# A change to a kernel

A Trainium2 kernel in raw Bass. Each change is traced through the code before it is run; then its result is given, and at the end why.

## The inputs

From the reference program:

~~~python
D_MODEL = 1024
BATCH = 1
SEQ = 512
DEPTH = 2
CTX_LEN = 256
GRID_W = 64
D_MIX = D_MODEL
W_ATTN = D_MIX // 4
W_FOURIER = D_MIX // 4
W_CONV = D_MIX // 4
W_POOL = D_MIX // 4
HEAD_DIM = 64
N_Q_HEADS = W_ATTN // HEAD_DIM
N_KV_HEADS = 2
Q_PER_KV = N_Q_HEADS // N_KV_HEADS
N_FOURIER_HEADS = 4
FOURIER_HEAD_DIM = W_FOURIER // N_FOURIER_HEADS
CONV_WIDTH = 31
POOL_WINDOWS = (2, 4, 8, 16)
POOL_GROUP = W_POOL // len(POOL_WINDOWS)
D_FF = -(-(8 * D_MODEL) // (3 * 256)) * 256
ROPE_THETA = 10000.0
Q_BLOCK = 128
EPS = 1e-6
ATTN_SCALE = HEAD_DIM ** -0.5
OFF_Q = 0
OFF_K = OFF_Q + N_Q_HEADS * HEAD_DIM
OFF_V = OFF_K + N_KV_HEADS * HEAD_DIM
OFF_F = OFF_V + N_KV_HEADS * HEAD_DIM
OFF_C = OFF_F + W_FOURIER
OFF_P = OFF_C + 2 * W_CONV
D_IN = OFF_P + W_POOL
RET_HEADS = 8
RET_DK = 64
RET_DV = 128
RET_CHUNK = 128
CONV_W = 1024
CONV_K = 3
MLA_HEADS = 8
MLA_NOPE = 128
MLA_ROPE = 64
MLA_DV = 128
Q_LORA = 384
KV_LORA = 256
ATTN_BLOCK = 128
ROPE_BASE = 10000.0
def setup_inputs(seed=0):
    out = dict(first_inputs(seed))
    for name, value in second_inputs(seed + 1).items():
        if name != "x":
            out[name + "_2"] = value
    return out
def setup_inputs(seed=0):
    import zlib
    import numpy as np
    out = dict(_drawn_inputs(seed))
    spreads = {}
    factors = {'g_norm1': 3.294,
     'q_norm_g': 8.0,
     'k_norm_g': 8.0,
     'conv_dw_b': 4.54,
     'conv_ln_g': 6.771,
     'conv_ln_b': 6.039,
     'pool_scale': 5.072,
     'post_norm_2': 3.716,
     'even_conv_b_2': 30.727,
     'ret_gn_2': 6.412,
     'q_a_norm_2': 8.0,
     'kv_a_norm_2': 4.925}
    for name, (base, spread) in spreads.items():
        noise = np.random.default_rng([zlib.crc32(name.encode()), seed]).standard_normal(out[name].shape)
        drawn = base * np.exp(spread * noise) if base else spread * noise
        out[name] = __import__('jax').numpy.asarray(drawn.astype(out[name].dtype))
    for name, factor in factors.items():
        out[name] = (out[name] * factor).astype(out[name].dtype)
    return out
~~~

## The kernel

This version passes the check below. Parts that the changes do not touch are left out, as marked.

~~~python
from contextlib import ExitStack
import numpy as np
import concourse.bass as bass
from concourse import mybir
F32 = mybir.dt.float32
F32R = mybir.dt.float32r
BF16 = mybir.dt.bfloat16
I32 = mybir.dt.int32
ALU = mybir.AluOpType
ACT = mybir.ActivationFunctionType
AX = mybir.AxisListType
P = 128
NX, NC = 512, 256
NT = NX + NC
# ... lines 15 to 17 left out
HN = 384
EPS = 1e-6
RING = 4
SBUF_END = 229312
# ... lines 22 to 33 left out
        self.name, self.kc, self.n, self.j0, self.at = name, kc, n, j0, at
# ... lines 35 to 49 left out
GEMM = {g.name: g for g in GEMMS}
# ... lines 51 to 70 left out
    bank, rank, b, used = [], [], 1, [0, 0]
# ... lines 72 to 117 left out
        before = mod_before(k)
# ... lines 119 to 133 left out
TWO_FIRST = ("win0", "fin00", "win1", "fin10", "eqk", "oin")
# ... lines 135 to 161 left out
        at += w
    return at
NPAR = _par_layout()
# ... lines 165 to 171 stand in the diff
    return at
NCON = _con_layout()
def wait(eng, sem, value):
    if value > 0:
        eng.wait_ge(sem, value)
# ... lines 177 to 223 left out
QK_ORDER = (0, 4, 1, 5, 2, 6, 3, 7)
# ... lines 225 to 228 left out
OPS, _at = {}, 0
for _name, _n in (("win0", 8), ("mix0", mix_ops(0)), ("fin00", 8), ("win1", 8), ("mix1", mix_ops(1)),
                  ("fin10", 8), ("eqk", 8), ("eg", 8), ("econv", 8), ("oin", 8), ("latent", 5), ("attn", 8), ("end", 0)):
    OPS[_name] = _at
    _at += _n
def build_program(nc, d):
    stack = ExitStack()
    with stack:
# ... lines 237 to 244 left out
        X = sb("resid", DC * NT)[:, :].rearrange("p (c t) -> p c t", c=DC)
        scratch_hi = top[0]
        XH = sb("operand_hi", DC * NT, F32R)[:, :].rearrange("p (c t) -> p c t", c=DC)
        scratch_lo = top[0]
        XL = sb("operand_lo", DC * NT, F32R)[:, :].rearrange("p (c t) -> p c t", c=DC)
# ... lines 250 to 254 left out
        cosT, sinT = sb("cosT", NX), sb("sinT", NX)
# ... lines 256 to 266 left out
        def co(name):
            a, w = CON[name]
            return con[:, a:a + w]
        ident, ones = co("ident"), co("ones")
# ... lines 271 to 274 left out
        PR = projf[:, :].rearrange("p (c t) -> p c t", c=6)
# ... lines 276 to 289 left out
        W = [sb(f"work{s}", NT) for s in range(8)]
# ... lines 291 to 317 left out
        UA = at("whole_first", 4 * NT, F32, region + 2 * NT * 4)[:, :].rearrange("p (c t) -> p c t", c=4)
        UB = at("whole_second", 4 * NT, F32, region + (HID + 2) * NT * 4)[:, :].rearrange("p (c t) -> p c t", c=4)
# ... lines 320 to 323 left out
        QK = sb("ret_qk", 8 * NX)[:, :].rearrange("p (c t) -> p c t", c=8)
# ... lines 325 to 344 left out
        QR = X[:, :, NX:NT]
        kr = sb("k_rope", NX)
        dprobs = [sb(f"dprobs{s}", NX) for s in range(4)]
# ... lines 348 to 351 left out
        LKH, LKL = (at(f"latent_kv_{x}", 2 * NX, F32R, SBUF_END - 8 * DC * P + x_at * 4)[:, :].rearrange("p (c t) -> p c t", c=2)
# ... lines 353 to 373 left out
        F, S = ps("prod0", 1024), ps("prod1", 2048)
        G = [F, S[:, 0:1024]]
        M0, M1, MM = S[:, 1024:2048], ps("misc1", 512), ps("misc2", 512)
        UB4 = M0[:, 0:HN], M0[:, 512:512 + HN], M1[:, 0:HN], MM[:, 0:HN]
        def sem(name):
            return stack.enter_context(nc.semaphore(name))
        ring_landed = [sem(f"ring_landed{s}") for s in range(RING)]
        panel_done = sem("panel_done")
        bank_free = [sem("bank_free0"), sem("bank_free1")]
        mod_step, shift_used, c_ready, c_landed = sem("mod_step"), sem("shift_used"), sem("c_ready"), sem("c_landed")
        pad_cleared, pad_ready = sem("pad_cleared"), sem("pad_ready")
        mod_copied, mod_picked, mod_read = sem("mod_copied"), sem("mod_picked"), sem("mod_read")
        pair_landed = [sem(f"pair_landed{s}") for s in range(DC)]
        modw_landed = [sem(f"modw_landed{s}") for s in range(7)]
        hi_ready, lo_ready = sem("hi_ready"), sem("lo_ready")
        t_sum, t_hi, t_lo = sem("t_sum"), sem("t_hi"), sem("t_lo")
        whole_ready = sem("whole_ready")
        w_sum, w_hi, w_lo, sum_lo = sem("w_sum"), sem("w_hi"), sem("w_lo"), sem("sum_lo")
        unit_done, unit_copied, unit_sum, unit_silu = sem("unit_done"), sem("unit_copied"), sem("unit_sum"), sem("unit_silu")
        half_ready, half_hi = sem("half_ready"), sem("half_hi")
        h_hi, h_lo, gated = sem("h_hi"), sem("h_lo"), sem("gated")
        par_landed, x_landed, small_landed = sem("par_landed"), [sem(f"x_landed{s}") for s in range(4)], sem("small_landed")
        con_landed = sem("con_landed")
        rope_landed, out_landed = sem("rope_landed"), sem("out_landed")
        sq_ready, sq_used, sd_ready, rs_ready = sem("sq_ready"), sem("sq_used"), sem("sd_ready"), sem("rs_ready")
        square_ready, square_added = sem("square_ready"), sem("square_added")
        t_ready, operand, operand_lo, odd_lo = sem("t_ready"), sem("operand"), sem("operand_lo"), sem("odd_lo")
        resid_ready = sem("resid_ready")
        conv_tick, dve_step, act_step = sem("conv_tick"), sem("dve_step"), sem("act_step")
        ft_ready, ft_copied, dft_landed, dft_used, fy_copied = (
            sem("ft_ready"), sem("ft_copied"), [sem(f"dft_landed{s}") for s in range(6)], sem("dft_used"), sem("fy_copied"))
        pair_scores, pair_negmax, pair_exp, pair_probs, pair_turned, pair_copied, pair_weighed = (
# ... lines 406 to 412 stand in the diff
        ln_sum, ln_centered, ln_scaled, ln_act, pool_ready = (
            sem("ln_sum"), sem("ln_centered"), sem("ln_scaled"), sem("ln_act"), sem("pool_ready"))
        decay_landed, ret_scores, ret_masked, ret_pv, ret_copied, ret_normed = (
            [sem(f"decay_landed{s}") for s in range(4)], sem("ret_scores"), sem("ret_masked"), sem("ret_pv"), sem("ret_copied"), sem("ret_normed"))
        ce_tick, trig = sem("ce_tick"), sem("trig")
        resid_turned, resid_copied, gain_landed, token_done = (
            sem("resid_turned"), sem("resid_copied"), sem("gain_landed"), sem("token_done"))
        token_square, token_bias, token_root, token_out = (
            sem("token_square"), sem("token_bias"), sem("token_root"), sem("token_out"))
# ... lines 422 to 424 left out
        def freed(eng, j):
            eng.wait_ge(bank_free[BANK[j]], RANK[j])
        def last(name):
# ... lines 428 to 433 stand in the diff
            return (M0[:, 512:1024], MM[:, 0:512])[a] if step == 1 else (F[:, 512:1024], S[:, 512:1024])[a]
        def token_bank(h, b):
            return ((F[:, 0:512], F[:, 512:1024], S[:, 0:512], S[:, 512:1024]), (M0[:, 0:512], M0[:, 512:1024], M1[:, 0:512], MM[:, 0:512]))[h][b]
# ... lines 437 to 440 left out
        def _(sp):
            sp.dma_start(par[:, :], d["par"]).then_inc(par_landed, 16)
            for s in range(4):
                sp.dma_start(X[:, 2 * s:2 * s + 2, :], d["xt"][:, 2 * s:2 * s + 2, :]).then_inc(x_landed[s], 16)
            def slot(r):
# ... lines 446 to 448 left out
                if kind == "panel" and i in HALVED:
# ... lines 450 to 452 left out
                    sp.wait_ge(w_lo, 3 * u + 2 + odd)
                    sp.wait_ge(sum_lo, 4 * u + (1 if odd else 4))
                elif kind == "panel":
                    sp.wait_ge(lo_ready, NTH[i])
                else:
                    sp.wait_ge(mod_step, mods_done(i))
            def load_mod(k):
                r = PLACE["mod", k]
                slot(r)
                sp.dma_start(ring[r % RING][:, 0:DC * P], d["wmod"][k - MOD_PE]).then_inc(ring_landed[r % RING], 16)
            def load_panel(j):
                r, g = PLACE["panel", j], next(g for g in GEMMS if j < g.j0 + g.n)
                slot(r)
                sp.dma_start(ring[r % RING][:, 0:g.kc * P], d[f"w{g.kc}"][g.at + j - g.j0]).then_inc(ring_landed[r % RING], 16)
            def load_own_mod(k):
                own = (k - MOD_RING) % 4 if k < MOD_WOUT else MOD_AT[k - MOD_WOUT][1]
                if k > MOD_WOUT:
                    if mod_before(k) is not None:
                        sp.wait_ge(mod_step, mods_done(mod_before(k)))
                    if own == 5:
                        sp.wait_ge(sum_lo, 4 * UNITS)
                    elif own == 6 and k >= MOD_LATE:
                        sp.wait_ge(panel_done, NTH[GEMM["fin10"].j0 + 2])
                    elif own == 6:
                        q = next(q for q in range(4) if MOD_AT[k - MOD_WOUT][0] <= last(f"fout0{q}"))
                        sp.wait_ge(h_lo, CHUNKS[0, q] + QUARTER[q])
                    elif k == MOD_NEXT + 1:
                        sp.wait_ge(rope_done, 8)
                elif k == MOD_WOUT:
                    sp.wait_ge(rope_done, 4)
                elif k >= MOD_RING + 4:
                    sp.wait_ge(mod_step, mods_done(k - 4))
                sp.dma_start(modw[own][:, :], d["wmod"][k - MOD_PE]).then_inc(modw_landed[own], 16)
            def load_pair(c):
# ... lines 487 to 492 stand in the diff
            load_panel(1)
            for c in range(2, DC):
                load_pair(c)
            own = MOD_RING
            for kind, j in ORDER[2:]:
                if kind == "mod":
# ... lines 499 to 504 stand in the diff
                for l in range(2):
                    if j == GEMM[f"wout{l}"].j0 + 1:
                        sp.wait_ge(panel_done, NTH[last(f"win{l}")])
                        for tb in range(6 - 2 * l):
                            sp.dma_start(dft[tb][:, :], d["dftx"][tb] if tb < 4 else d["dftc"][tb - 4]).then_inc(dft_landed[tb], 16)
                if j == GEMM["wout0"].j0 + 3:
                    sp.wait_ge(operand_lo, OPS["mix0"] + mix_order(0)["pool", 1, 0] + 1)
# ... lines 512 to 519 left out
            for b in range(NX // P):
                for h in range(2):
                    sp.wait_ge(token_out, 2 * b + h + 1)
                    sp.dma_start(d["out"][:, b, NX * h:NX * h + NX], token_resid(h, b)).then_inc(out_landed, 16)
            sp.wait_ge(out_landed, 16 * 2 * (NX // P))
        @block.gpsimd
        def _(pool):
            def odd_lows(name):
                width = NX if name == "fin10" else NT
                for c in range(1, DC, 2):
                    pool.wait_ge(operand, OPS[name] + c + 1)
# ... lines 531 to 557 left out
        def _(pe):
            n = dict(sq=0, inst=0, rope=0, turn=0, added=0, direct=0, spread=0, fy=0)
            def panel(name, p, high, low, width, first, stop, order=range(DC), ready=None):
# ... lines 561 to 563 left out
                if first == 0:
                    pe.wait_ge(lo_ready, NTH[j])
                    wait(pe, bank_free[b], RANK[j] - 1)
# ... lines 567 to 578 left out
            def big(name, high, low, width, ready=0, after=None, hidden=None, begin=0, panels=None):
                g = GEMM[name]
                def first_ready(k):
                    if name in MODULATED and k % 2:
                        pe.wait_ge(odd_lo, DC // 2 * MODULATED.index(name) + k // 2 + 1)
                    elif hidden is not None:
                        pe.wait_ge(h_lo, hidden + k + 1)
                    else:
                        wait(pe, operand_lo, ready + k + 1)
                two = name in TWO_FIRST and begin == 0
                for i in range(g.kc + 1 if two else 0):
                    for p in range(2):
                        if 0 <= i - p < g.kc:
                            panel(name, p, high, low, width(p) if callable(width) else width, i - p, i - p + 1, ready=first_ready)
                for p in range(2 if two and after is not None else 0):
                    after(p)
                for p in range(2 if two else begin, g.n if panels is None else panels):
                    panel(name, p, high, low, width(p) if callable(width) else width, 0, g.kc, ready=None if p else first_ready)
                    if after is not None:
                        after(p)
            xh, xl = (lambda k: XH[:, k, :]), (lambda k: XL[:, k, :])
            def halves(q):
# ... lines 601 to 605 left out
                for u in units_of(q):
                    i0 = 7 * (u - units_of(q)[0])
                    for idx, (bank, (high, low)) in enumerate(steps):
# ... lines 609 to 614 left out
                        if idx == 0:
                            wait(pe, unit_copied, 3 * u)
                        elif idx == 1:
                            wait(pe, unit_sum, 4 * u)
# ... lines 619 to 630 left out
            def sum_squares(nchunks, width, sq_tiles, by_head=False, total=None, out=None, gap=0):
# ... lines 632 to 634 left out
                wait(pe, sd_ready, n["inst"])
# ... lines 636 to 663 left out
            def rms(nchunks, width, sq_tiles, by_head=False, free=None, total=None):
                wait(pe, rope_done, n["rope"])
                wait(pe, ret_copied, 8 if n["rope"] > 8 else 0)
# ... lines 667 to 671 left out
            def turn(src, nb, free, half=None):
                free()
                if half is None:
                    half = 512 * (n["turn"] % 2) if nb == 4 else 0
                for tb in range(nb):
# ... lines 677 to 687 stand in the diff
                    nk = P * (qb + 1)
                    wait(pe, exp_done, 2 * (i - 1))
                    for a in range(2):
                        pe.matmul(unit_bank(i, a)[:, 0:nk], QN[:, 2 * hp + a, P * qb:P * qb + P], KN[:, 2 * hp + a, 0:nk],
                                  start=True, stop=False)
                    for a in range(2):
                        part = slice(64 * a, 64 * a + 64)
                        mm = pe.matmul(unit_bank(i, a)[:, 0:nk], QR[part, 2 * hp + qb // 2, P * (qb % 2):P * (qb % 2) + P],
                                       kr[part, 0:nk], start=False, stop=True)
                    mm.then_inc(scores_ready, 1)
                def turn_probs(i):
                    for a in range(2):
                        pe.wait_ge(probs_ready, 2 * i + a + 1)
                        wait(pe, probsT_copied, 2 * (i - 1) + a + 1)
# ... lines 702 to 705 left out
                def weigh(hp):
                    for a in range(2):
                        pe.wait_ge(probsT_copied, 2 * (4 * hp + 3) + a + 1)
                        wait(pe, gated, 2 * (hp - 1) + a + 1 if hp else 0)
# ... lines 710 to 713 left out
                def oout(q, blocks):
                    h, j = q // 4, GEMM["oout"].j0 + q
                    pe.wait_ge(lo_ready, NTH[j])
                    for b in blocks:
                        for i in range(2):
                            k = 2 * (q % 4) + i
                            pe.wait_ge(operand_lo, OPS["attn"] + k + 1)
# ... lines 721 to 748 left out
            def mixers(l):
# ... lines 750 to 837 left out
                def scores(i):
                    h, q0, nq, k0, nk = pairs[i]
                    wait(pe, pair_exp, 2 * (before + i))
                    for qb in range(nq):
                        for c0 in range(0, nk, NX):
                            cn = min(NX, nk - c0)
                            for a in range(2):
                                rows, o = slice(64 * a, 64 * a + 64), 1024 * a + nk * qb + c0
# ... lines 846 to 872 left out
                def wout(p, first, stop):
                    def ready(k):
# ... lines 875 to 899 left out
            def modulate(c):
                bank = (M1, MM)[c % 2]
                wait(pe, mod_read, c - 1)
# ... lines 903 to 915 left out
            def first_panels(p, k):
                panel("win0", p, xh, xl, NT, k, k + 1, ready=lambda k: pe.wait_ge(operand_lo, k + 1))
# ... lines 918 to 950 left out
            for l in range(2):
# ... lines 952 to 954 left out
                def qk_norm(p, l=l):
                    if 2 <= p - 3 <= 5:
                        sum_squares(1, win_width(l, p - 1), W, True)
# ... lines 958 to 965 stand in the diff
                big(f"win{l}", xh, xl, lambda p, l=l: win_width(l, p), ready=OPS[f"win{l}"], after=qk_norm, panels=12,
                    begin=0 if l else 2)
                mixers(l)
                big(f"wout{l}", xh, xl, width, begin=2)
                rms(1, width, W, total=W[1])
                for q in range(4):
                    if l or q == 0:
                        big(f"fin{l}{q}", xh, xl, width, ready=OPS[f"fin{l}0"], panels=None if l else PLAIN_FIRST)
                    if l == 0:
                        halves(q)
                    big(f"fout{l}{q}", lambda k: HH[:, k, :], lambda k: HL[:, k, :], width, hidden=CHUNKS[l, q])
            rms(1, NX, W, total=fh)
# ... lines 978 to 987 stand in the diff
                wait(pe, ret_masked, 3 * pair - (1 if step == 1 else 0) if step < 2 else 3 * pair + 1)
                if step == 1 and pair == 0:
                    pe.wait_ge(sd_ready, n["inst"])
                for jb, c0, cn in RET_STEPS[step]:
                    o = c0 - RET_STEPS[step][0][1]
                    for a in range(2):
                        part = slice(64 * a, 64 * a + 64)
                        mm = pe.matmul(ret_bank(step, a)[:, o:o + cn], QK[part, 4 + pair, jb * P:(jb + 1) * P],
                                       QK[part, pair, jb * P:NX], start=True, stop=True)
                mm.then_inc(ret_scores, 1)
            def ret_weigh(h):
                pe.wait_ge(ret_masked, 3 * (h // 2) + 3)
                pe.wait_ge(turn_copied, 2 + h + 1)
                wait(pe, ret_copied, h)
                if h == 0:
                    pe.wait_ge(rope_done, 16)
                steps = [s for step in RET_STEPS for s in step]
                for q, (jb, c0, cn) in enumerate(steps):
                    mm = pe.matmul(M1[:, jb * P:NX], VE[:, jb, h * P:(h + 1) * P], scT[h % 2][:, c0:c0 + cn],
# ... lines 1007 to 1013 stand in the diff
                    if p:
                        ret_weigh(p - 2)
                    ret_scores_step(p // 2, 0)
# ... lines 1017 to 1024 left out
            def eg_after(p):
                if p == 0:
                    turn_value("ev", last("ev"), 0)
                if p < 2:
                    ret_weigh(6 + p)
# ... lines 1030 to 1036 stand in the diff
            big("econv", xh, xl, NX)
            big("eout1", lambda k: MH[:, k, :], lambda k: ML[:, k, :], NX, ready=OPS["econv"])
            rms(1, NX, W, total=W[1])
            rms(DC, NX, W, free=lambda: pe.wait_ge(resid_ready, DC))
            big("oin", xh, xl, NX, ready=OPS["oin"])
            def latent_norm(p):
                if p in (0, 2):
                    sum_squares(3 - p // 2, NX, WL)
                elif p == 1:
# ... lines 1046 to 1054 stand in the diff
                    return
                h = p // 4
                if h == 0:
                    pe.wait_ge(operand_lo, OPS["latent"] + 5)
                    pe.wait_ge(rope_done, n["rope"])
                    pe.wait_ge(sd_ready, n["inst"])
                else:
                    pe.wait_ge(resid_copied, 4)
                for b in range(4):
                    for i in range(4):
                        mm = pe.transpose(token_bank(1, b)[:, P * i:P * i + P], X[:, 4 * h + i, P * b:P * b + P], ident)
# ... lines 1066 to 1076 stand in the diff
            pe.wait_ge(rope_done, n["rope"])
            attention()
        @block.scalar
        def _(act):
            n = dict(sq=0, added=0, inst=0, mp=0, t=0, turn=0, fy=0)
            eps = co("eps")
# ... lines 1083 to 1087 left out
            def stage(name, evac=None, after=None, norm_follows=False, panels=None):
# ... lines 1089 to 1122 left out
            def halves(q):
# ... lines 1124 to 1127 left out
                def hidden_half(u, half):
                    act.wait_ge(half_ready, 2 * u + (2 if half == 0 else 1))
                    nc.scalar.activation(HH[:, unit_chunk(q, u), HN * half:HN * half + HN], (U2t, C22t)[half][:, :],
                                         ACT.Copy).then_inc(half_hi, 1)
                for u in units_of(q):
                    i0 = 7 * (u - first)
                    for idx in range(7):
                        act.wait_ge(unit_done, 7 * u + idx + 1)
                        if idx == 0:
                            if u == first and q:
                                act.wait_ge(mod_step, mods_done(max(MOD_WOUT + m for m, (j, own) in enumerate(MOD_AT) if own == 6 and j < fout)))
                            wait(act, half_ready, 2 * u - 2)
# ... lines 1140 to 1458 left out
            def by_token(dst, p, half=None):
                act.wait_ge(turned, n["turn"] + 1)
                half = 512 * (n["turn"] % 2) if half is None else half
# ... lines 1462 to 1578 left out
        def _(dve):
            n = dict(inst=0, step=0, rope=0, squared=0, added=0, spread=0, op=0, conv=0, tap=0)
            def link(ins):
                n["step"] += 1
                ins.then_inc(dve_step, 1)
                dve.wait_ge(dve_step, n["step"])
# ... lines 1585 to 1613 left out
            def low_operand(dst, src, hi, scale=None):
                dve.wait_ge(operand, n["op"] + 1)
                if scale is None:
                    ins = nc.vector.tensor_tensor(dst, src, hi.bitcast(F32), ALU.subtract)
                else:
                    ins = nc.vector.scalar_tensor_tensor(dst, src, scale, hi.bitcast(F32), ALU.mult, ALU.subtract)
# ... lines 1620 to 1628 left out
            def first_norm():
                def low(c):
                    dve.wait_ge(operand, c + 1)
                    for s, (t0, tn) in enumerate(SEGS):
                        ins = nc.vector.scalar_tensor_tensor(XL[:, c, t0:t0 + tn], W[4 + c % 4][:, t0:t0 + tn],
# ... lines 1634 to 1637 left out
                for c in range(DC):
# ... lines 1639 to 1643 left out
                    for s, (t0, tn) in enumerate(SEGS):
                        ins = nc.vector.scalar_tensor_tensor(W[4 + c % 4][:, t0:t0 + tn], X[:, c, t0:t0 + tn],
# ... lines 1646 to 1653 left out
            def norm_mod(l, which, width):
# ... lines 1655 to 1658 left out
                def low(c):
                    dve.wait_ge(operand, ops + c + 1)
                    for s, (t0, tn) in enumerate(ws):
                        m = 2 * ((24 if which else 0) + c) + s
                        ins = nc.vector.scalar_tensor_tensor(XL[:, c, t0:t0 + tn], unsplit(name, c)[:, t0:t0 + tn],
# ... lines 1664 to 1666 left out
                for c in range(DC):
# ... lines 1668 to 1671 left out
                    for s, (t0, tn) in enumerate(ws):
                        a = 16 * which + 8 * s + c
                        ins = nc.vector.scalar_tensor_tensor(unsplit(name, c)[:, t0:t0 + tn], X[:, c, t0:t0 + tn], afac[:, a:a + 1],
# ... lines 1675 to 1689 left out
            def norm_post(Yt, gain, Wt):
                r = invert(NX, Wt)
                for c in range(DC):
# ... lines 1693 to 1703 stand in the diff
                wait(dve, mod_step, mods_done(k - 1) + conditions[0])
                for s in conditions:
                    col = par[:, PAR["mod0"][0] + 2 * k + s:PAR["mod0"][0] + 2 * k + s + 1]
# ... lines 1707 to 1726 left out
            def modulation(l, which):
                m3 = pa(f"mod{l}").rearrange("p (m s) -> p m s", s=2)
                for s in range(2):
                    ins = nc.vector.scalar_tensor_tensor(afac[:, 16 * which + 8 * s:16 * which + 8 * s + 8],
# ... lines 1731 to 1733 left out
            def gated_add(name, l, segs, m0, after=None, squares=None):
                g = GEMM[name]
                for p in range(g.n):
# ... lines 1737 to 1742 left out
                    for s, (t0, tn) in enumerate(segs):
                        col = 2 * (m0 + p) + s
                        ins = nc.vector.scalar_tensor_tensor(X[:, p, t0:t0 + tn], G[b][:, t0:t0 + tn],
# ... lines 1746 to 1752 left out
            def operand_sums():
                dve.wait_ge(odd_lo, DC // 2)
                dve.wait_ge(whole_ready, DC // 2)
                A, B, one, two = UA, UB, slice(0, HN), slice(HN, NT)
# ... lines 1757 to 1829 left out
                    link(nc.vector.tensor_scalar(ang, ang, co("inv"), None, ALU.mult))
# ... lines 1831 to 1842 left out
            def attention():
                def tops(i):
                    nk, s = P * (units2[i][1] + 1), 2 * (i % 4)
                    dve.wait_ge(scores_ready, i + 1)
                    for a in range(2):
                        diag = unit_bank(i, a)[:, nk - P:nk]
                        ins = nc.vector.tensor_tensor(diag, diag, co("mask"), ALU.add)
# ... lines 1850 to 1882 left out
            def mixers(l, beside, behind):
# ... lines 1884 to 1886 left out
                def between(i, c):
                    for step in BETWEEN[l].get((i, c), []):
                        kind = step[0]
                        if kind == "mean":
                            dve.wait_ge(ln_sum, l + 1)
                            for a in range(2):
                                ins = nc.vector.scalar_tensor_tensor(acc[:, a, 0:wide], F[:, 0:wide], -1.0 / 256, acc[:, a, 0:wide],
# ... lines 1894 to 1897 left out
                        elif kind == "spread":
                            inverted(width)
                            for a in range(2):
                                ins = nc.vector.tensor_tensor(acc[:, a, 0:wide], acc[:, a, 0:wide],
# ... lines 1902 to 1952 left out
            for l in range(2):
# ... lines 1954 to 1970 left out
                def conv_tap(c, tap, wide=ACC_W if l == 0 else NX, dwa=dwa, dwba=dwba, ticks=ticks):
# ... lines 1972 to 1974 left out
                    else:
                        dve.wait_ge(conv_tick, ticks[c])
                        ins = nc.vector.scalar_tensor_tensor(o, glu[:, c, tap:tap + wide], w, o, ALU.mult, ALU.add)
# ... lines 1978 to 1991 left out
                for c in range(2):
# ... lines 1993 to 1995 left out
                    for s, (t0, tn) in enumerate(segs):
                        ins = nc.vector.tensor_tensor(glu[:, c, GLU_AT[s]:GLU_AT[s] + tn], G[b][:, t0:t0 + tn],
# ... lines 1998 to 2011 left out
                for p in range(5, 11):
# ... lines 2013 to 2017 left out
                    if 2 <= p - 4 <= 5:
                        c, tw = p - 4, win_width(l, p - 2)
                        r = inverted(tw)
# ... lines 2021 to 2027 stand in the diff
                    u, hi_part, lo_part = pp[:, c, :], slice(64, P), slice(0, 64)
                    e = PP_W
                    if part == 0:
                        link(nc.vector.tensor_tensor(pA[:, 1:e], u[:, 0:e - 1], u[:, 1:e], ALU.add))
                        if c == 0:
                            nc.vector.tensor_tensor(pB[hi_part, 2:e - 2], pA[hi_part, 1:e - 3], pA[hi_part, 3:e - 1], ALU.add)
                            link(nc.vector.tensor_copy(pB[lo_part, 2:e - 2], pA[lo_part, 2:e - 2]))
                        else:
                            link(nc.vector.tensor_tensor(pB[:, 2:e - 2], pA[:, 1:e - 3], pA[:, 3:e - 1], ALU.add))
# ... lines 2037 to 2041 left out
                    for s, (t0, tn) in enumerate(segs):
                        a = PP_AT[s]
                        for side, q in enumerate((a, a + tn - 8)):
                            tab = co("edge")[:, 16 * c + 8 * side:16 * c + 8 * side + 8]
                            ins = nc.vector.tensor_tensor(pB[:, q:q + 8], pB[:, q:q + 8], tab, ALU.mult)
                    link(ins)
                    for s, (t0, tn) in enumerate(segs):
                        a = PP_AT[s]
                        ins = nc.vector.scalar_tensor_tensor(pp[:, c, a:a + tn], pB[:, a:a + tn], co("invw")[:, c:c + 1],
# ... lines 2051 to 2078 left out
                for q in range(4):
# ... lines 2080 to 2082 left out
                    for p in range(g.n if l else PLAIN_FIRST if q == 0 else 0):
# ... lines 2084 to 2086 left out
                        if p % 2:
# ... lines 2088 to 2090 left out
                            wait(dve, h_lo, e)
# ... lines 2092 to 2114 left out
                freed(dve, last(f"fout{l}3"))
                freed(dve, last(f"fout{l}3") - 1)
                if l == 0:
                    dve.wait_ge(mod_step, mods_done(MOD_NEXT - 1))
                    modulation(1, 0)
            norm_plain([X[:, c, 0:NX] for c in range(DC)], pa("pre")[:, 0:8], W, XH, XL)
# ... lines 2121 to 2127 stand in the diff
                    for a in range(2):
                        if step == 0:
                            dve.wait_ge(decay_landed[2 * (pair % 2) + a], 16 * (pair // 2 + 1))
                            wait(dve, ret_pv, 2 * pair - 1 + a)
                        for _, c0, cn in RET_STEPS[step]:
                            o = c0 - RET_STEPS[step][0][1]
                            ins = nc.vector.tensor_tensor(scT[a][:, c0:c0 + cn], ret_bank(step, a)[:, o:o + cn],
# ... lines 2135 to 2190 left out
            freed(dve, last("eout0"))
            freed(dve, last("eout0") - 1)
# ... lines 2193 to 2197 left out
            freed(dve, last("eout1"))
            freed(dve, last("eout1") - 1)
            norm_post(Y, pa("post")[:, 0:8], W)
            dve.wait_ge(resid_ready, 8)
# ... lines 2202 to 2211 stand in the diff
                return nc.vector.tensor_tensor(WY[4 * h + b][:, :], token_bank(h, b)[:, 0:NX], gain[:, NX * h:NX * h + NX], ALU.mult)
            dve.wait_ge(gain_landed, 16)
            for b in range(4):
                token_gain(0, b)
            nc.vector.tensor_scalar(stat[:, 8:12], stat[:, 0:4], 1.0 / 1024, EPS, ALU.mult, ALU.add).then_inc(token_bias, 1)
            for b in range(4):
                link(token_gain(1, b))
                dve.wait_ge(token_root, b + 1)
                link(nc.vector.reciprocal(stat[:, 12 + b:13 + b], stat[:, 12 + b:13 + b]))
# ... lines 2221 to 2228 left out
def panels(inp):
    by = {}
# ... lines 2231 to 2268 left out
def parameters(inp):
    par = np.zeros((P, NPAR), np.float32)
    def put(name, v):
        a, w = PAR[name]
        par[:, a:a + w] = v
# ... lines 2274 to 2286 left out
    put("cb", chunked(inp["even_conv_b_2"][0]))
    put("gn", chunked(inp["ret_gn_2"][0]))
    put("qa", chunked(inp["q_a_norm_2"][0]))
    put("c", np.stack([chunked(inp["c"][0]), chunked(inp["c_ctx"])], axis=2).reshape(P, 16))
    put("kva", chunked(inp["kv_a_norm_2"][0]))
    return par
def constants():
    con = np.zeros((P, NCON), np.float64)
    def put(name, v):
        a, w = CON[name]
        con[:, a:a + w] = v
# ... lines 2298 to 2309 stand in the diff
    edge = np.ones((P, 2, 2, 8))
    for c in range(2):
        for q in range(8):
            w = win[:, c]
# ... lines 2314 to 2320 stand in the diff
    return con.astype(np.float32)
def dft_tables():
    out = []
    for nn in (NX, NC):
        a = 2 * np.pi * (np.outer(np.arange(nn), np.arange(nn)) % nn) / nn
        s = 1.0 / np.sqrt(nn * 64.0)
        t = np.stack([np.cos(a) * s, np.sin(a) * s], axis=1)
        out.append(t.reshape(nn // P, P, 2 * nn).astype(np.float32))
    a = 2 * np.pi * (np.outer(np.arange(64), np.arange(64)) % 64) / 64
    d = np.zeros((2, 64, 2, 2, 64))
    for b in range(2):
        d[b, :, 0, b] = np.cos(a)
        d[b, :, 1, b] = -np.sin(a)
    return out[0], out[1], d.reshape(P, 256).astype(np.float32)
def rope_tables():
# ... lines 2336 to 2342 stand in the diff
    return np.where(rel >= 0, np.exp(lg[:, None, None] * np.maximum(rel, 0)) * 0.125, 0.0).astype(np.float32)
def kernel(**inputs):
    import concourse.bacc as _bacc
# ... lines 2346 to 2350 left out
    small = np.zeros((2, P, 1536), np.float32)
# ... lines 2352 to 2377 left out
~~~

## The check

Each version is built for the chip and then run in the instruction-level simulator with its race detector on. The run must end, and the outputs must be finite and agree with the reference within bounds. A version can fail by a data race, a semaphore race, a deadlock, NaN or inf, wrong values, a read of memory that it has not written, or a refusal by the build. The simulator fills memory that was never written with NaN and refuses most reads of bytes that still belong to an earlier tile.

## Change 1, to the kernel above

~~~diff
--- before.py
+++ after.py
@@ -165,7 +165,7 @@
 CON = {}
 def _con_layout():
     at = 0
-    for name, w in (("ident", 128), ("ones", 128), ("perm1", 128), ("perm2", 128), ("mask", 128),
+    for name, w in (("ident", 128), ("ones", 128), ("mask", 128),
                     ("invw", 2), ("edge", 32), ("inv", 1), ("eps", 1), ("half", 2), ("pick", 2)):
         CON[name] = (at, w)
         at += w
@@ -406,7 +406,8 @@
             sem("pair_scores"), sem("pair_negmax"), sem("pair_exp"), sem("pair_probs"), sem("pair_turned"), sem("pair_copied"),
             sem("pair_weighed"))
         mp_ready, rb_ready, turned, turn_copied = sem("mp_ready"), sem("rb_ready"), sem("turned"), sem("turn_copied")
-        qk_normed, rot_ready, rope_done = sem("qk_normed"), sem("rot_ready"), sem("rope_done")
+        qk_normed, rope_done = sem("qk_normed"), sem("rope_done")
+        swapped = [sem(f"swapped{s}") for s in range(2)]
         scores_ready, negmax_ready, exp_done = sem("scores_ready"), sem("negmax_ready"), sem("exp_done")
         probs_ready, probsT_ready, probsT_copied, pv_done = (
             sem("probs_ready"), sem("probsT_ready"), sem("probsT_copied"), sem("pv_done"))
@@ -428,6 +429,13 @@
             return GEMM[name].j0 + GEMM[name].n - 1
         def win_width(l, p):
             return NT if l == 0 or p in (6, 7, 8) else NX
+        def swap_tile(k):
+            if k >= 16:
+                return dprobs[2 + k % 2]
+            return (W[4], W[6 if k < 8 else 0])[k % 2][:, 0:NX]
+        def swap_count(k):
+            two = len(range(k % 2, min(k + 1, 8), 2))
+            return 16 * (2 * two + 4 * (len(range(k % 2, k + 1, 2)) - two))
         def unit_bank(i, a):
             return G[i % 2][:, NX * a:NX * a + NX]
         def ret_bank(step, a):
@@ -487,6 +495,29 @@
                 if c > 5:
                     sp.wait_ge(shift_used, 2 * (c - 6) + 1)
                 sp.dma_start(mod_pair[(0, 1, 2, 3, 4, 5, 0, 2)[c]][:, :], d["wpair"][c]).then_inc(pair_landed[c], 16)
+            def swap(k, chunk, tile):
+                wait(sp, rope_done, k - 1)
+                step, by = (2, 1) if k < 8 else (1, 32)
+                for half in range(2 if k < 8 else P // by):
+                    to, of = half, half ^ 1
+                    rows = (lambda h: slice(h, P, 2)) if k < 8 else (lambda h: slice(by * h, by * h + by))
+                    sp.dma_start(tile[rows(to)], chunk[rows(of)]).then_inc(swapped[k % 2], 16)
+            def swaps_after(j):
+                for l in range(2):
+                    for c in {12: (2,), 13: (3,), 14: (4, 5)}.get(j - GEMM[f"win{l}"].j0, ()):
+                        sp.wait_ge(qk_normed, 4 * l + c - 1)
+                        swap(4 * l + c - 2, PR[:, c, 0:NX], swap_tile(4 * l + c - 2))
+                p = j - GEMM["eqk"].j0 - 5
+                if 0 <= p < 8:
+                    freed(sp, GEMM["eqk"].j0 + p)
+                    swap(8 + p, QK[:, QK_ORDER[p], :], swap_tile(8 + p))
+                if j == GEMM["ogate"].j0 + 4:
+                    freed(sp, GEMM["oin"].j0 + 5)
+                    swap(16, kr[:, 0:NX], swap_tile(16)[:, 0:NX])
+                c = j - GEMM["ok"].j0 - 1
+                if 0 <= c < 4:
+                    freed(sp, GEMM["oq"].j0 + 8 + c)
+                    swap(17 + c, QR[:, 2 * c:2 * c + 2, :], swap_tile(17 + c)[:, 0:NX].rearrange("p (a t) -> p a t", a=2))
             load_pair(0)
             load_panel(0)
             load_pair(1)
@@ -499,6 +530,7 @@
                     load_mod(j)
                     continue
                 load_panel(j)
+                swaps_after(j)
                 if j == 3:
                     sp.wait_ge(shift_used, 6)
                     sp.dma_start(silu_c[:, :], d["c"]).then_inc(c_landed, 16)
@@ -677,11 +709,6 @@
                     mm = pe.transpose(M0[:, half + tb * P:half + (tb + 1) * P], src[:, tb * P:(tb + 1) * P], ident)
                 mm.then_inc(turned, 1)
                 n["turn"] += 1
-            def rotate(chunk, perm):
-                wait(pe, rope_done, n["rope"])
-                o = M1[:, 0:NX] if len(chunk.shape) == 2 else M1[:, 0:NX].rearrange("p (a t) -> p a t", a=2)
-                pe.matmul(o, perm, chunk, start=True, stop=True).then_inc(rot_ready, 1)
-                n["rope"] += 1
             def attention():
                 def scores(i):
                     hp, qb = units2[i]
@@ -958,8 +985,7 @@
                     if 2 <= p - 4 <= 5:
                         spread_roots(win_width(l, p - 2), W, lambda: wait(pe, qk_normed, 4 * l + p - 6))
                     if 2 <= p - 5 <= 5:
-                        pe.wait_ge(qk_normed, 4 * l + p - 6)
-                        rotate(PR[:, p - 5, 0:NX], co("perm1"))
+                        n["rope"] += 1
                     if p == 10:
                         freed(pe, GEMM[f"win{l}"].j0 + 8)
                         turn(W[5], NT // P, lambda: None)
@@ -978,10 +1004,6 @@
             def turn_value(name, j, half=None):
                 freed(pe, j)
                 turn((vfD if name == "ov" else vfE)[j % 2], NX // P, lambda: wait(pe, turn_copied, n["turn"] - (half is None)), half)
-            def rotate_chunk(p):
-                if 0 <= p < 8:
-                    freed(pe, GEMM["eqk"].j0 + p)
-                    rotate(QK[:, QK_ORDER[p], :], co("perm2"))
             def ret_scores_step(pair, step):
                 if step == 0:
                     pe.wait_ge(rope_done, 8 + 2 * pair + 2)
@@ -1007,7 +1029,6 @@
                                    start=(q == 0), stop=(q == 3))
                 mm.then_inc(ret_pv, 1)
             def ev_after(p):
-                rotate_chunk(7 if p == 0 else 8)
                 if p:
                     turn_value("ev", GEMM["ev"].j0 + p - 1, 0)
                 if p % 2 == 0:
@@ -1030,7 +1051,8 @@
                 spread_roots(NX, W, lambda: pe.wait_ge(*((ret_normed, p) if p else (turn_copied, 10))))
                 if p < 7:
                     sum_squares(1, NX, W)
-            big("eqk", xh, xl, NX, ready=OPS["eqk"], after=lambda p: rotate_chunk(p - 1))
+            big("eqk", xh, xl, NX, ready=OPS["eqk"])
+            n["rope"] += 8
             big("ev", xh, xl, NX, after=ev_after)
             big("eg", xh, xl, NX, after=eg_after)
             big("eout0", lambda k: MH[:, k, :], lambda k: ML[:, k, :], NX, ready=OPS["eg"])
@@ -1046,9 +1068,6 @@
                     spread_roots(NX, WL)
                 elif p == 3:
                     spread_roots(NX, WL, lambda: pe.wait_ge(t_ready, 4 * DC + 8 + 8 + 3))
-                elif p == 4:
-                    freed(pe, GEMM["oin"].j0 + 5)
-                    rotate(kr[:, 0:NX], co("perm2"))
             big("ogate", xh, xl, NX, after=latent_norm)
             def turn_resid(p):
                 if p not in (1, 5):
@@ -1066,11 +1085,8 @@
                     mm.then_inc(resid_turned, 1)
             big("oq", lambda k: LQH[:, k, :], lambda k: LQL[:, k, :], NX, ready=OPS["latent"], after=turn_resid)
             pe.wait_ge(resid_copied, 8)
-            def rotate_query(p):
-                if p % 2 == 0:
-                    freed(pe, GEMM["oq"].j0 + 8 + p // 2)
-                    rotate(QR[:, p:p + 2, :], co("perm2"))
-            big("ok", lambda k: LKH[:, k, :], lambda k: LKL[:, k, :], NX, ready=OPS["latent"] + 3, after=rotate_query)
+            n["rope"] += 5
+            big("ok", lambda k: LKH[:, k, :], lambda k: LKL[:, k, :], NX, ready=OPS["latent"] + 3)
             big("ov", lambda k: LKH[:, k, :], lambda k: LKL[:, k, :], NX,
                 after=lambda p: turn_value("ov", GEMM["ov"].j0 + p - 1) if p else None)
             turn_value("ov", last("ov"))
@@ -1693,11 +1709,12 @@
                     t = Wt[4 + c % 2][:, 0:NX]
                     link(nc.vector.scalar_tensor_tensor(t, Yt[:, c, :], gain[:, c:c + 1], r, ALU.mult, ALU.mult))
                     nc.vector.tensor_tensor(X[:, c, 0:NX], X[:, c, 0:NX], t, ALU.add).then_inc(resid_ready, 1)
-            def rope(chunk, tmp, three=False):
+            def rope(chunk, three=False):
                 view = (lambda a: a.rearrange("p (a t) -> p a t", a=2)) if three else (lambda a: a)
-                dve.wait_ge(rot_ready, n["rope"] + 1)
+                k, tmp = n["rope"], swap_tile(n["rope"])[:, 0:NX]
+                dve.wait_ge(swapped[k % 2], swap_count(k))
                 n["rope"] += 1
-                link(nc.vector.tensor_tensor(view(tmp), view(M1[:, 0:NX]), view(sinT[:, :]), ALU.mult))
+                link(nc.vector.tensor_tensor(view(tmp), view(tmp), view(sinT[:, :]), ALU.mult))
                 link(nc.vector.tensor_tensor(chunk, chunk, view(cosT[:, :]), ALU.mult))
                 nc.vector.tensor_tensor(chunk, chunk, view(tmp), ALU.add).then_inc(rope_done, 1)
             def modulate(k, w, conditions=range(2)):
@@ -2021,7 +2038,7 @@
                         nc.vector.scalar_tensor_tensor(PR[:, c, 0:tw], PR[:, c, 0:tw], pa(f"qg{l}" if c < 4 else f"kg{l}"), r,
                                                        ALU.mult, ALU.mult).then_inc(qk_normed, 1)
                     if 2 <= p - 5 <= 5:
-                        rope(PR[:, p - 5, 0:NX], W[4][:, 0:NX])
+                        rope(PR[:, p - 5, 0:NX])
                     conv_taps(((25, 30, 35, 40, 45, 50), (25, 35, 45, 53, 57, 62))[l][p - 5])
                 def pooling(c, part, g=g, segs=segs):
                     freed(dve, g.j0 + 11 + c)
@@ -2121,7 +2138,7 @@
             dve.wait_ge(act_step, 2)
             for p in range(8):
                 freed(dve, GEMM["eqk"].j0 + p)
-                rope(QK[:, QK_ORDER[p], :], W[4][:, 0:NX])
+                rope(QK[:, QK_ORDER[p], :])
             for pair in range(4):
                 for step in range(3):
                     dve.wait_ge(ret_scores, 3 * pair + step + 1)
@@ -2202,10 +2219,10 @@
             norm_plain([X[:, c, 0:NX] for c in range(DC)], pa("pre")[:, 8:16], W, XH, XL)
             norm_plain([LAT[:, c, :] for c in range(3)], pa("qa"), WL, LQH, LQL)
             norm_plain([LAT[:, c, :] for c in range(3, 5)], pa("kva"), WL, LKH, LKL)
-            rope(kr[:, 0:NX], dprobs[2][:, 0:NX])
+            rope(kr[:, 0:NX])
             for c in range(4):
                 freed(dve, GEMM["oq"].j0 + 8 + c)
-                rope(QR[:, 2 * c:2 * c + 2, :], dprobs[2][:, 0:NX], True)
+                rope(QR[:, 2 * c:2 * c + 2, :], True)
             attention()
             def token_gain(h, b):
                 dve.wait_ge(token_square, 4 * h + b + 1)
@@ -2298,12 +2315,6 @@
     i = np.arange(P)
     put("ident", np.eye(P))
     put("ones", 1.0)
-    perm1, perm2 = np.zeros((P, P)), np.zeros((P, P))
-    for m in range(P):
-        perm1[m ^ 1, m] = 1.0 if m % 2 else -1.0
-        perm2[m ^ 32, m] = 1.0 if m % 64 >= 32 else -1.0
-    put("perm1", perm1)
-    put("perm2", perm2)
     put("mask", np.where(i[None, :] <= i[:, None], 0.0, -1e30))
     win = np.array([2, 4, 8, 16])[np.stack([i // 64, 2 + i // 64], axis=1)]
     put("invw", 1.0 / win)
@@ -2314,7 +2325,8 @@
             edge[:, c, 0, q] = w / np.minimum(w, q + w // 2)
             edge[:, c, 1, q] = w / np.minimum(w, 8 - q + w // 2)
     put("edge", edge.reshape(P, 32))
-    put("inv", (10000.0 ** (-(np.arange(0, 64, 2, dtype=np.float32)) / np.float32(64)))[i % 32][:, None])
+    put("inv", (10000.0 ** (-(np.arange(0, 64, 2, dtype=np.float32)) / np.float32(64)))[i % 32][:, None]
+        * np.where(i % 64 >= 32, 1.0, -1.0)[:, None])
     put("eps", EPS)
     put("pick", i[:, None] % 32 == np.arange(2)[None, :])
     put("half", i[:, None] // 64 == np.arange(2)[None, :])
@@ -2336,7 +2348,7 @@
     inv = 10000.0 ** (-np.arange(16) / 16.0)
     row, col = np.arange(NX) // 64, np.arange(NX) % 64
     ang = np.concatenate([np.outer(inv, row), np.outer(inv, col)])[(np.arange(P) % 64) // 2]
-    return np.cos(ang).astype(np.float32), np.sin(ang).astype(np.float32)
+    return np.cos(ang).astype(np.float32), (np.sin(ang) * np.where(np.arange(P) % 2, 1.0, -1.0)[:, None]).astype(np.float32)
 def decay_tables():
     lg = np.log1p(-np.exp2(-5.0 - np.arange(8)))
     rel = np.arange(NX)[None, :] - np.arange(P)[:, None]
~~~

### Trace

1. The hunks in order.
- `_con_layout`: `perm1` and `perm2` go.
- Semaphores: `rot_ready` goes, `swapped[0..1]` comes.
- Helpers: `swap_tile` (W[4]/W[6] for k<8, W[4]/W[0] for 8..15, dprobs[2]/[3] after) and `swap_count`.
- SP: `swap` and `swaps_after`, called after every `load_panel`.
- PE: `rotate` goes, with its matmul into M1 and its `rope_done` wait.
- PE, `qk_norm`: `pe.wait_ge(qk_normed, 4 * l + p - 6)` and the rotation become `n["rope"] += 1`.
- PE, eqk/ev/ogate/ok: rotations go, `n["rope"]` gets +8 and +5.
- DVE `rope`: waits on `swapped`, multiplies the tile by sinT in place. Callers lose their tmp argument.
- Tables: the sign moves into `inv` and the sin table.

2. Do the signs agree? Old output row m is chunk[m^1], plus for odd m and minus for even m. The new sin table carries +1 odd, -1 even. perm2 gave plus for m%64>=32, and `inv` carries the same sign; cosine is even and sine odd. The range reduction in lines 1831 to 1842 is left out, so a negative angle is not checked there. The algebra is right.

3. Rows of the swap. For k<8, half 0 writes rows 0,2,..126 from 1,3,..127, and half 1 the reverse: two DMAs. For k>=8 there are four DMAs of 32 rows, blocks 0<-1, 1<-0, 2<-3, 3<-2, so every row of the tile is written. Partition stepping is in dim 0 only, which agrees with the Trainium skill's DMA rule on taking the partition from dim 0. QR chunks are [32,2,256] on both sides. Nothing wrong in shape.

4. Counts. k=0: 16*2=32. k=2: 64. k=6: 128. k=8: 16*(2*4+4)=192. k=16: 16*(8+20)=448. Can a later DMA fill an earlier count? swap k+2 on the same semaphore waits `rope_done` >= k+1, thus after rope k passed its wait. Each wait is on the full sum, as the Trainium skill's DMA page asks (only a complete count means landed). The same wait keeps the tile until rope k has read it.

5. Does the SP queue deadlock in win? Panels 4..7 give chunks 2..5. Loading win panel 12 needs at most the ring entry four back, panel 8 if no mods lie between. PE reaches panel 8 after `qk_norm(7)`, whose spread waits qk_normed 1, given by DVE at p=6. Then swap 0 goes and DVE at p=7 continues. Load 13 needs panel 9's low half, which DVE gives at p=7 before rope 0. Load 14 needs panel 10's low half, which DVE gives at p=8 after rope 0. Swap 3 needs qk_normed 4 and rope_done 2, given at p=9 and p=8. No cycle in the printed lines; the position of the MOD_WOUT load that waits rope_done 4 is left out.

6. Retention. DVE does eight ropes before any mask. Swap 15 follows load eqk+12 = ev+4, needing ev+0's low half. PE waits for that before it starts ev+0, thus before `ev_after(0)`, so a later wait on `ret_masked` does not stop it. ret_scores pair 0 needs rope_done 10, from swaps 8 and 9 at eqk+5 and +6. This ordering works, with the decay loads unseen.

7. MLA. kr is swapped after `freed(oin+5)`, QR chunk c after `freed(oq+8+c)`. `turn_resid` at h=0 now waits rope_done 16 rather than 17. What did 17 guard? The DVE read of M1 in rope, and rope reads no PSUM now. QR is columns 512..767 of X and the transposes read columns 0..511. That smaller wait is harmless.

8. Now the removed PE waits in `qk_norm`. Before, at p=10 PE ran `pe.wait_ge(qk_normed, 4 * l + 4)` (10-6), then rotated, and after that `turn(W[5], NT // P, lambda: None)`. What did this wait cover? DVE's norm of chunk c multiplies PR by `r` from `inverted(tw)` and increments `qk_normed`. PE's `spread_roots` takes a free-wait on `qk_normed` for the previous chunk: 1 at p=7, 2 at p=8, 3 at p=9. So that count frees the spread's output, on which r depends. At p=9 the spread for chunk 5 is written; its reader gives qk_normed 4l+4.

9. Which bank is it? The spread body and `inverted` are left out, but printed calls tell. In the eg phase `spread_roots(NX, W, lambda: pe.wait_ge(... (turn_copied, 10)))` waits at p=0 for the evacuation of a turn, and `turn` writes only M0. So the spread's target is the turn's bank, M0. Width also agrees: chunks 4 and 5 have width NT = 768 (panels 6 and 7), and among M0 (1024), M1 (512), MM (512) only M0 holds 768 in one piece, F and S[:,0:1024] being panel banks.

10. After the change, what orders PE's turn at p=10 behind DVE's chunk-5 read? `turn` calls `free()`, which is `lambda: None`, and nb=6 gives half=0, so it transposes into M0[:, 0:768], the columns the spread used. `freed(pe, win.j0 + 8)` concerns the copy of panel 8 out of F or S. The p=9 spread waited only for qk_normed 4l+3. The `2 <= p-4 <= 5` arm ends at p=9 and the sum arm at p=8. `n["rope"] += 1` waits for nothing. No printed PE wait before that turn reaches qk_normed 4l+4; an unseen ACT chain could supply one.

11. Can the timing meet? DVE reads chunk 5's spread at its p=9, after rope 1, which now waits for a DMA with a fixed cost near 2 µs, and after conv taps. PE no longer waits for ropes at each p, so PE runs ahead while DVE falls behind. PE may overwrite M0 before or during DVE's read, in both layers. The Trainium skill's PSUM page makes TensorE write against VectorE read of one bank and quadrant a collision, and queue order on PE does not order DVE.

12. The remaining removed waits: M1's next users waited for rope reads that no longer exist. W[4], W[6], W[0] and dprobs[3] as DMA targets follow qk_normed or a freed panel; whether the angle scratch lies in W[0] or W[4] is unseen.

13. Weighing: swap data, counts and visible queue order hold. The lost qk_normed 4l+4 wait before a turn with an empty free is the fault met first, in win0. The forecast is a data race on M0 between PE transposes and DVE's last q/k norm. What remains open is a hidden ACT ordering that might cover it, or a hidden SP wait that deadlocks first.

Verdict before the run: it fails with a data race (chance of passing: 15 in 100).

### Result

The version failed with a data race.

~~~text
PsumBankConflict: PSUM bank conflict (core 0): PE WRITE(prod1) and the earlier DVE READ(prod1) both use PSUM bank 4, partitions 0-31, and nothing orders them: the earlier instruction is DVE instruction #162 and engine PE is only synchronized with DVE instructions through #152.
Prior Instruction I-16762 : DVE TensorScalarPtr wait:S[rb_ready]>=5 out=[dt.float32@proj_69_set+3840:[[4608, 128], [1, 768]]] in=[dt.float32@proj_69_set+3840:[[4608, 128], [1, 768]], dt.float32@par_60_set+209:[[461, 128], [1, 1]], dt.float32@prod1_set+1024:[[2048, 128], [1, 768]]] op0=AluOpType.mult reverse0=False op1=AluOpType.mult reverse1=False apply_transpose=False is_tensor_scalar_addr=False is_scalar_tensor_tensor=True is_tensor_tensor_scan=False negate_second_output=False  update:S[qk_normed]++1
Current Instruction I-2613 :  PE Matmult wait:S[bank_free1]>=5 out=[dt.float32@prod1_set+1024:[[2048, 128], [1, 128]]] in=[dt.float32@con_61_set:[[424, 128], [1, 128]], dt.float32@work5_80_set:[[768, 128], [1, 128]]] start_tensor_calc=True stop_tensor_calc=True is_transpose=True tile_size=(128, 128) tile_position=(0, 0) 
~~~

## Trying a fix

Step 10 found it. The DVE instruction writes projf offset 3840 = 5 * 768, chunk 5, reading 768 columns of M0 (prod1 offset 1024), and updates qk_normed. The PE instruction transposes work5 into M0 after bank_free1 reaches 5. Its empty free lacks qk_normed 4l+4.

~~~diff
--- before.py
+++ after.py
@@ -989,5 +989,5 @@
                     if p == 10:
                         freed(pe, GEMM[f"win{l}"].j0 + 8)
-                        turn(W[5], NT // P, lambda: None)
+                        turn(W[5], NT // P, lambda: pe.wait_ge(qk_normed, 4 * l + 4))
                 big(f"win{l}", xh, xl, lambda p, l=l: win_width(l, p), ready=OPS[f"win{l}"], after=qk_norm, panels=12,
                     begin=0 if l else 2)
~~~

The turn now starts only after chunk 5's norm has read M0, in both layers. DVE gives that count at p=9 after rope 1, whose swap follows load 13; rope 2 comes later, so the printed order shows no cycle. The left-out position of the MOD_WOUT load, which waits for rope_done 4, could still deadlock the SP queue. Unseen users of W[4], W[6] and W[0] could race with the swap DMAs, which the first fault may have hidden. Chance of passing: 66 in 100.

The patched version passed the check.

The pass confirms that the added wait closes the race and leaves no deadlock in the check; the forecast's risks in the `MOD_WOUT` load and the scratch tiles did not show, and the patched version was not run on a chip. It cures the fault by ordering the turn behind chunk 5's read. It gives up the unsafe overlap of the two and keeps the DMA swaps.

## Why change 1 failed

A TensorE write and a VectorE read of one PSUM bank and quadrant must be ordered; the rule comes from the message and the PSUM page named in step 11. Before the change, `pe.wait_ge(qk_normed, 4 * l + p - 6)` stood before `rotate` and, through PE's in-order queue, also protected the later turn. By that page a chip can be harmed too, by collision error 1004 and wrong data, if the two overlap; not run on a chip.

The trace in hindsight. Steps 8 to 10 decided it: they found the lost count and the bank. One wording in step 1 is loose: the opening `load_panel(0)` and `load_panel(1)` have no `swaps_after` behind them, and no swap falls there. Step 9 inferred the spread's bank because its body is left out; the message confirms it. The ACT ordering that step 10 left open does not cover this pair. The patched version's pass settles, for the simulator, the left-out parts of steps 2, 5, 6 and 12: negative angles, SP and decay loads, and scratch tiles. Step 11's "in both layers" is likely for layer 1: the message shows one pair, and the patch adds the wait in both layers at once, so no run tests layer 1 alone.

To carry over. When an instruction is removed together with the wait before it, check what else on that in-order queue relied on the wait, especially a later PSUM write whose own free condition is empty.
